# A change to a kernel

A Trainium2 kernel in raw Bass. Each change is traced through the code before it is run; then its result is given, and at the end why.

## The inputs

From the reference program:

~~~python
D_MODEL = 1024
BATCH = 1
SEQ = 256
DEPTH = 2
DN_HEADS = 8
DN_HEAD_DIM = 128
DN_WIDTH = DN_HEADS * DN_HEAD_DIM
DN_CONV = 4
DN_CHUNK = 64
SWA_Q_HEADS = 16
SWA_KV_HEADS = 2
SWA_HEAD_DIM = 64
SWA_GROUP = SWA_Q_HEADS // SWA_KV_HEADS
SWA_WIDTH = SWA_Q_HEADS * SWA_HEAD_DIM
SWA_KV_WIDTH = SWA_KV_HEADS * SWA_HEAD_DIM
WINDOW = 128
SWA_BLOCK = 128
ROPE_THETA = 500000.0
ROPE_DIM = SWA_HEAD_DIM // 4
D_FF = 2816
FFN_CONV = 3
EPS = 1e-6
IN_SIZES = (3 * DN_WIDTH, DN_WIDTH, DN_HEADS, DN_HEADS, SWA_WIDTH, SWA_KV_WIDTH, SWA_KV_WIDTH, D_MODEL, D_MODEL)
IN_TOTAL = 4 * DN_WIDTH + 2 * DN_HEADS + SWA_WIDTH + 2 * SWA_KV_WIDTH + 2 * D_MODEL
ATT_HEADS = 8
ATT_HEAD_DIM = 64
ATT_WIDTH = ATT_HEADS * ATT_HEAD_DIM
IDX_HEADS = 4
IDX_DIM = 64
TOPK_MAX = 256
Q_BLOCK = 128
M_HEADS = 4
M_HEAD_DIM = 128
M_WIDTH = M_HEADS * M_HEAD_DIM
CHUNK = 128
CONV_K = 4
ROPE_THETA_2 = 10000.0
_drawn_inputs = setup_inputs
def setup_inputs(seed=0):
    out = dict(first_inputs(seed))
    for name, value in second_inputs(seed + 1).items():
        if name != "x":
            out[name + "_2"] = value
    return out
def setup_inputs(seed=0):
    import zlib
    import numpy as np
    out = dict(_drawn_inputs(seed))
    spreads = {}
    factors = {'norm_mix': 2.865,
     'dn_norm': 3.683,
     'swa_q_norm': 8.0,
     'swa_k_norm': 8.0,
     'ffn_conv_b': 3.102,
     'ffn1_norm_2': 4.249,
     'mix_norm_2': 2.928,
     'conv_b_2': 25.696,
     'q_norm_2': 8.0,
     'k_norm_2': 8.0,
     'm_norm_2': 6.422,
     'ffn2_norm_2': 6.161}
    for name, (base, spread) in spreads.items():
        noise = np.random.default_rng([zlib.crc32(name.encode()), seed]).standard_normal(out[name].shape)
        drawn = base * np.exp(spread * noise) if base else spread * noise
        out[name] = jnp.asarray(drawn.astype(out[name].dtype))
    for name, factor in factors.items():
        out[name] = (out[name] * factor).astype(out[name].dtype)
    return out
~~~

## The kernel

This version passes the check below. Parts that the changes do not touch are left out, as marked.

~~~python
from contextlib import ExitStack
import numpy as np
import concourse.bass as bass
from concourse import mybir
F32 = mybir.dt.float32
I32 = mybir.dt.int32
F32R = mybir.dt.float32r
ALU = mybir.AluOpType
ACT = mybir.ActivationFunctionType
AXX = mybir.AxisListType.X
P = 128
T = 256
D = 1024
KT = D // P
LAYERS = 2
# ... lines 16 to 24 left out
NS = 3
TOPK = T // 4
# ... lines 27 to 41 stand in the diff
    c[:, C_IDENT:C_IDENT + P] = i == j
    c[:, C_ONES:C_ONES + P] = 1.0
    c[:, C_TRIU:C_TRIU + P] = i <= j
    c[:, C_BLK:C_BLK + P] = (i // 64) == (j // 64)
    for at, half in ((C_PERM1, 8), (C_PERM2, 32)):
        m = np.zeros((P, P), np.float32)
        for base in (0, 64):
            for r in range(half):
                m[base + r + half, base + r] = -1.0
# ... lines 51 to 59 stand in the diff
    c[:, C_SIN2:C_SIN2 + T] = np.sin(ang)
    c[:, C_SWA:C_SWA + P] = np.where(j <= i, 0.0, NEG)
    c[:, C_SWA + P:C_SWA + 2 * P] = np.where(j > i, 0.0, NEG)
    c[:, C_SWA + 2 * P:C_SWA + 3 * P] = np.where(j <= i, 0.0, NEG)
    c[:, C_CAUS:C_CAUS + P] = np.where(j <= i, 0.0, NEG)
    c[:, C_CAUS + 2 * P:C_CAUS + 3 * P] = np.where(j <= i, 0.0, NEG)
    inv1 = (500000.0 ** (-np.arange(8, dtype=np.float32) / np.float32(8))).astype(np.float32)
    lane = np.arange(P) % 64
    c[:, C_COL + COL_EPS] = EPS
    c[:, C_COL + COL_QS] = np.log(128.0 ** -0.5)
# ... lines 70 to 75 stand in the diff
VC = dict(ffn_conv=0, ffn_conv_b=66)
VD = dict(ffn1_norm_2=0, mix_norm_2=8, ffn2_norm_2=16, conv_w_2=24, conv_b_2=56, q_norm_2=64, k_norm_2=65, m_norm_2=66)
# ... lines 78 to 85 left out
SIDE = [(0, 2), (0, 3)] + [(0, i) for i in range(8, 24)] + [(1, i) for i in range(24)]
def side_after(chunks):
    even = lambda chunks_, loads: [i * chunks_ // loads for i in range(loads)]
    at = {}
# ... lines 90 to 128 left out
def build(nc, a, out):
# ... lines 130 to 149 left out
    R = {key: r for r, key in enumerate(k for k in turns if k[0] not in unbanked)}
    with ExitStack() as ctx:
        def sb(name, *shape, dt=F32):
            return ctx.enter_context(nc.sbuf_tensor(name, list(shape), dt))
        bank = [ctx.enter_context(nc.psum_tensor(f"bank{i}", [P, 512], F32)) for i in range(8)]
        L, B = bank[0:2], bank[2:8]
        LV = [b[:, :].rearrange("p (m t) -> p m t", m=2) for b in L]
# ... lines 157 to 162 left out
        ccol = sb("ccol", P, KT)
        modc = sb("modc", P, 48)
        scol = sb("scol", P, 16)
        cosr = sb("cosr", P, T)
        sinr = sb("sinr", P, T)
# ... lines 168 to 183 left out
        acc = sb("acc", P, 2, D)
        acc_at = nc.sbuf_base - 4 * 2 * D
        side = [sb(f"side{i}", P, 2 * D) for i in range(2)]
        def ar(at, *shape):
            n = int(np.prod(shape))
            v = arena[:, at:at + n]
            if len(shape) == 2:
                return v.rearrange("p (a b) -> p a b", a=shape[0])
            if len(shape) == 3:
                return v.rearrange("p (a b c) -> p a b c", a=shape[0], b=shape[1])
            return v
        qkv = ar(0, 24, T)
# ... lines 196 to 201 stand in the diff
        CV, RV = ar(10240, 2, 512), ar(11264, 2, 512)
        T1, TU, TL = ar(16384, 2, 512), ar(17408, 2, 512), ar(18432, 2, 512)
        flat = lambda v: v.rearrange("p a b -> p (a b)")
        RSQ = [flat(gab[:, 2 * j:2 * j + 2, :]) for j in range(4)] + [flat(gbb[:, 4:6, :])]
        rtmp = flat(gbb[:, 6:8, :])
        xin2 = ar(6144, 2, D)
# ... lines 208 to 214 left out
        XV = ar(11264, 2, 512)
# ... lines 216 to 238 left out
        IT = zf[:, 1152:1920].rearrange("p (a b) -> p a b", a=2)
# ... lines 240 to 253 left out
        def k(at, n=P):
            return K[:, at:at + n]
        def col(i):
            return K[:, C_COL + i:C_COL + i + 1]
        ident, ones = k(C_IDENT), k(C_ONES)
        def vc(tile, l, row):
            return vcol[:, VT[tile, l], row:row + 1]
        VT = {(t_, l): (3 * l + t_ if t_ < 3 else 6 + l) for t_ in range(4) for l in range(LAYERS)}
        def bcast(v, n):
# ... lines 263 to 268 stand in the diff
        x_landed = sem("x_landed")
        k_landed = sem("k_landed")
# ... lines 271 to 276 left out
        mod_summed = sem("mod_summed")
        head_sum_done = sem("head_sum_done")
        decay_sums = sem("decay_sums")
# ... lines 280 to 286 stand in the diff
        step_done = sem("step_done")
        osum_done = sem("osum_done")
        rope_sum = sem("rope_sum")
        rope_turned = sem("rope_turned")
# ... lines 291 to 310 left out
        side_landed = [ctx.enter_context(nc.semaphore(f"side_landed{i}")) for i in range(2)]
        side_summed = sem("side_summed")
# ... lines 313 to 335 left out
        d_gcc = sem("d_gcc")
        d_coef = sem("d_coef")
# ... lines 338 to 343 stand in the diff
        rope_added = sem("rope_added")
        rows_masked = sem("rows_masked")
# ... lines 346 to 375 left out
        w_copied = sem("w_copied")
        in_copied = sem("in_copied")
# ... lines 378 to 389 left out
        offdiag_ready = sem("offdiag_ready")
# ... lines 391 to 400 left out
        rope_squared = sem("rope_squared")
        w_landed = [ctx.enter_context(nc.semaphore(f"weights_landed{i}")) for i in range(NS)]
        v_chain, a_chain = vector_order, scalar_order
# ... lines 404 to 410 left out
        def release(key):
            kind, l, i = key
            if kind == "adr":
                return mod_ready, GROUPS.index((l, i)) + 1
            if kind == "qkv":
                return conv_done, 12 * l + i + 1
            if kind == "qk":
                return conv_scaled, 4 * l + i + 1
            if kind in ("aq", "qi"):
                return q_scaled, 3 * l + 2 * (kind == "qi") + i + 1
            if kind == "om":
                return om_scaled, 2 * l + i + 1
            if kind in ("swq", "z", "ga", "gb", "vm"):
                return in_copied, INC[key]
            if kind in ("dno", "swo"):
                return merged, 8 * l + 4 * (kind == "swo") + i + 1
            if kind == "wo":
                return x_done, X0["wo", l] + 2 * i + 2
            if kind == "out":
                return x_done, X0["out", l] + i + 1
            if kind == "ua":
                return fconv_done, FP * l + i + 1
            fi = {"ul": l, "g1": 2 + 2 * l, "u1": 2 + 2 * l, "g2": 3 + 2 * l, "u2": 3 + 2 * l}[kind]
            if kind[0] == "g":
                return gate_scaled, FP * (fi - 2) + i + 1
            return hidden_ready, FP * fi + i + 1
# ... lines 437 to 441 left out
        PLACE, PREV, last_in = {}, {}, {}
        for key in R:
            at = key[2] % 3 if key[0] == "qkv" else R[key] % 2
# ... lines 445 to 447 left out
        rope_bank = [L[1 - R["adr", l, 3] % 2] for l in range(LAYERS)]
# ... lines 449 to 462 left out
        for l in range(LAYERS):
            for tile, rows in ((0, VA), (1, VB), (2, VC), (3, VD)):
                for name, r0 in rows.items():
                    src = a[name][l]
                    if name in ("swa_q_norm", "swa_k_norm", "q_norm_2", "k_norm_2"):
                        src = src.rearrange("(a n) -> a n", a=1)
# ... lines 469 to 471 left out
                    if name == "conv_w_2":
                        src = src.rearrange("k a (j p) -> (k a j) p", p=P)
                    elif name == "m_norm_2":
                        pass
                    elif len(src.shape) == 2:
                        src = src.rearrange("k (j p) -> (k j) p", p=P)
# ... lines 478 to 480 left out
        for at, name, n in ((R_ALOG, "dn_a_log", 16), (R_DTB, "dn_dt_bias", 16), (R_SINK, "swa_sinks", 32), (R_GB, "gate_b_2", 16)):
# ... lines 482 to 486 left out
        KV_AHEAD = ((0,), (1, 2), (3,), ())
# ... lines 488 to 571 left out
        def _(pe):
# ... lines 573 to 676 left out
            def rope_turn_late(l, j):
                n = 5 * l + j
                pe.wait_ge(rope_normed, n + 1)
                if j:
                    pe.wait_ge(rope_added, n)
                else:
                    pe.wait_ge(rope_factor, 5 * l + 5)
                src = swq[:, 2 * j:2 * j + 2, :] if j < 4 else kd[:, :, :]
                mm(rope_bank[l][:, :], k(C_PERM1), src, start=True, stop=True).then_inc(rope_turned, 1)
                cnt["rn"] += 1
                cnt["rp"] += 1
# ... lines 688 to 715 left out
            def weigh(hh, n, store, v_of):
                banks = store[4]
                pe.wait_ge(probs_copied, n + 1)
                pair, nb = cnt["pv"] // 2, len(banks)
# ... lines 720 to 801 left out
            def last_down(kc, l, fi, summed):
                wh, wl = down_start(kc, l, FP - 1, fi)
                for u in range(4):
# ... lines 805 to 811 left out
                    if summed is not None and u >= 2:
                        sum_pair(summed, u - 2)
                if summed is not None:
                    sum_pair(summed, 2)
                    sum_pair(summed, 3)
# ... lines 817 to 842 stand in the diff
                    at = 2 * (c % 4) + m
                    for t in range(KT):
                        last = mm(L[r % 2][:, at:at + 1], w[:, t, m * P:(m + 1) * P], ccol[:, t:t + 1], start=(t == 0), stop=(t == KT - 1))
# ... lines 846 to 850 left out
            def reduce_start(g, made):
                r = R["adr", 0, g]
                for c in made:
                    for m in range(2):
                        at = 2 * (c % 4) + m
                        last = mm(L[r % 2][:, at:at + 1], acc[:, g, at * P:(at + 1) * P], ones[:, 0:1], start=True, stop=True)
                last.then_inc(mod_summed, 1)
            pe.wait_ge(c_landed, 48)
            tr(L[1][:, 0:KT], crow[0:KT, :], ident[0:KT, 0:KT]).then_inc(c_turned, 1)
# ... lines 860 to 870 left out
            for j in range(2):
                pe.wait_ge(side_landed[j], 16)
# ... lines 873 to 879 left out
            mm(B[2][:, T:2 * T], ones[0:1, :], posf[0:1, :], start=True, stop=True).then_inc(start_transposed, 1)
# ... lines 881 to 883 left out
            for l in range(LAYERS):
# ... lines 885 to 891 left out
                for i in range(4):
# ... lines 893 to 895 left out
                    for n in (8 * l + 2 * i, 8 * l + 2 * i + 1):
# ... lines 897 to 899 left out
                        mm(B[n % 2][:, :], ones, HSQ[:, n % 8, :], start=True, stop=True).then_inc(head_sum_done, 1)
                if l == 0:
                    pe.wait_ge(k_landed, 16)
# ... lines 903 to 909 stand in the diff
                for g in range(4):
# ... lines 911 to 917 stand in the diff
                    for j in range(4):
                        mm(B[b + 1][:, j * P:(j + 1) * P], qkv[:, 8 + h0 + j, tk], qkv[:, h0 + j, tk], start=True, stop=True)
                    for j in range(4):
# ... lines 921 to 936 stand in the diff
                        tr(for_k[:, j * P:(j + 1) * P], qkv[:, 8 + h0 + j, tk], ident)
# ... lines 938 to 997 stand in the diff
                    for j in range(4):
                        last = mm(B[hh][:, j * P:(j + 1) * P], Y[:, hh, j, :], VX[:, hh, j, :], start=True, stop=True)
                    last.then_inc(step_done, 1)
                for hh in range(2):
                    pe.wait_ge(y_updated, last_level + 3 + hh)
# ... lines 1003 to 1020 left out
                pe.wait_ge(rope_added, 5 * l + 5)
# ... lines 1022 to 1044 left out
            for l in range(LAYERS):
# ... lines 1046 to 1075 left out
                def index(hh):
                    if hh >= 2:
                        pe.wait_ge(index_read, 4 * l + hh - 1)
                    b, lo = B[hh % 2], 64 * (hh % 2)
                    kk = kd[lo:lo + 64, 1, :]
                    mm(b[:, 0:P], swq[lo:lo + 64, 4 + hh // 2, 0:P], kk[:, 0:P], start=True, stop=True)
                    mm(b[:, P:3 * P], swq[lo:lo + 64, 4 + hh // 2, P:T], kk, start=True, stop=True).then_inc(index_done, 1)
# ... lines 1083 to 1139 left out
        def _(dve):
            v = nc.vector
            count = [0]
            def then(*ins):
                for i in ins:
                    i.then_inc(v_chain, 1)
                count[0] += len(ins)
                dve.wait_ge(v_chain, count[0])
# ... lines 1148 to 1177 left out
                v.tensor_tensor(cols, L[R["adr", l, g] % 2][:, 0:KT], vcol[:, va, KT * g:KT * g + KT], ALU.add).then_inc(mod_ready, 1)
# ... lines 1179 to 1313 left out
            def attention_gated(l, last_copies):
# ... lines 1315 to 1322 left out
                def out_low(i):
                    dve.wait_ge(out_rounded, 4 * l + i + 1)
                    pair = slice(2 * i, 2 * i + 2)
# ... lines 1326 to 1407 left out
            for l in range(LAYERS):
# ... lines 1409 to 1429 left out
                v.tensor_tensor(sm2(0, 8), sm2(3, 8), over(nea[:, 8 * l:8 * l + 8], 2), ALU.mult).then_inc(d_glog, 1)
# ... lines 1431 to 1439 left out
                rope_piece = lambda j: swq[:, 2 * j:2 * j + 2, :] if j < 4 else kd[:, :, :]
                halves_of = lambda ap: ap.rearrange("p (m t) -> p m t", m=2)
                def rope_norm(j):
                    dve.wait_ge(rope_factor, 5 * l + j + 1)
# ... lines 1444 to 1458 stand in the diff
                f4 = lambda ap: ap.rearrange("p (a b) -> p a b", a=4)
                def exponents(g):
# ... lines 1461 to 1471 left out
                    v.tensor_tensor(tl, over(k(C_ML), 4), t1, ALU.subtract).then_inc(d_exponent, 1)
                def rows(g):
# ... lines 1474 to 1476 left out
                    then(v.tensor_tensor(QM[:, g, :, :], f4(B[b + 1][:, :]), f4(TU[:, g % 2, :]), ALU.mult),
                         v.tensor_tensor(LL[:, g, :, :], f4(B[b + 2][:, :]), bcast(beta[:, c, h0:h0 + 4], P), ALU.mult))
                    if c == 1:
# ... lines 1480 to 1505 stand in the diff
                    dve.wait_ge(kv_transposed, 4 * l + g + 1)
# ... lines 1507 to 1522 stand in the diff
                    for n in range(first, past):
                        dst, b = places[n]
                        dve.wait_ge(step_done, 12 * l + n + 1)
                        v.tensor_copy(dst, f4(B[b][:, :])).then_inc(step_copied, 1)
# ... lines 1527 to 1530 left out
                def split_merge(i):
                    dve.wait_ge(merge_rounded, 4 * l + i + 1)
                    pair = slice(2 * i, 2 * i + 2)
                    v.tensor_tensor(h_low[:, pair, :], mrg[:, pair, :], h_high[:, pair, :].bitcast(F32), ALU.subtract).then_inc(merge_split, 1)
                for i in range(4):
# ... lines 1536 to 1539 left out
                    v.tensor_tensor(mrg[:, 2 * i:2 * i + 2, :], LV[R[key] % 2], gab[:, 2 * i:2 * i + 2, :], ALU.mult).then_inc(merged, 1)
                for i in range(4):
# ... lines 1542 to 1547 left out
                    v.tensor_tensor(mrg[:, 2 * i:2 * i + 2, :], mrg[:, 2 * i:2 * i + 2, :], y2, ALU.add).then_inc(merged, 1)
# ... lines 1549 to 1551 left out
                for i in range(4):
# ... lines 1553 to 1555 left out
                    for m in range(2):
                        t = 2 * i + m
                        v.scalar_tensor_tensor(out=x[:, t, :], in0=LV[R[key] % 2][:, m, :], scalar=modc[:, 16 + t:17 + t],
                                                   in1=x[:, t, :], op0=ALU.mult, op1=ALU.add).then_inc(x_done, 1)
# ... lines 1560 to 1592 left out
            for l in range(LAYERS):
# ... lines 1594 to 1640 left out
                def index(hh):
                    dve.wait_ge(index_read, 4 * l + hh + 1)
                    ins = []
                    for c, cols in ((0, slice(0, P)), (1, slice(P, 3 * P))):
                        src, w = IT[:, hh % 2, cols], wi[:, c, hh:hh + 1]
                        if hh:
                            ins.append(v.scalar_tensor_tensor(out=IX[:, cols], in0=src, scalar=w, in1=IX[:, cols], op0=ALU.mult, op1=ALU.add))
                        else:
                            ins.append(v.tensor_scalar(IX[:, cols], src, w, None, ALU.mult))
                    then(ins[0])
                    ins[1].then_inc(index_added, 1)
                    dve.wait_ge(index_added, 4 * l + hh + 1)
# ... lines 1653 to 1735 left out
        def _(act):
            a_ = nc.scalar.activation
            count = [0]
            def then(*ins):
                for i in ins:
                    i.then_inc(a_chain, 1)
                count[0] += len(ins)
                act.wait_ge(a_chain, count[0])
# ... lines 1744 to 1830 left out
            def round_pair(store):
                high, banks = store[2], store[4]
                pair = pairs[0]
# ... lines 1834 to 1890 left out
            for l in range(LAYERS):
# ... lines 1892 to 1910 left out
                a_(kd[:, :, :], B[2][:, :].rearrange("p (g t) -> p g t", g=2), ACT.Copy).then_inc(in_copied, 1)
                vb = VT[1, l]
                for i in range(13):
# ... lines 1914 to 1916 left out
                    if l == 0 and i == 0:
                        act.wait_ge(start_v, 3)
                        then(a_(sinr[:, :], ta, ACT.Sin))
                        a_(cosr[:, :], tc_, ACT.Sin, bias=col(COL_HPI), scale=-1.0).then_inc(start_a, 1)
                    if i >= 1:
                        silu_of_conv(12 * l + i - 1, qkv[:, 2 * i - 2:2 * i, :])
                for i in range(4):
                    split(SI["z", l, i] + 2)
                    act.wait_ge(chunk_multiplied, M["z", l, i] + 1)
                    a_(zbuf[:, 2 * i:2 * i + 2, :], LV[R["z", l, i] % 2], ACT.Silu).then_inc(in_copied, 1)
                nc.scalar.preload_act_table_set("natural_log_exp_and_others")
                for i in range(4):
                    split(min(SI["swq", l, i] + 2, SI["swq", l, 3] + 1))
                    act.wait_ge(chunk_multiplied, M["swq", l, i] + 1)
                    a_(swq[:, 2 * i:2 * i + 2, :], LV[R["swq", l, i] % 2], ACT.Copy).then_inc(in_copied, 1)
# ... lines 1932 to 1938 left out
                for g in range(4):
# ... lines 1940 to 1943 left out
                        kcs = sm(8, 8)[:, 4 * g:4 * g + 4]
                        then(a_(kcs, kcs, ACT.Exp))
# ... lines 1946 to 1970 stand in the diff
                        for j in (2 * (i % 2), 2 * (i % 2) + 1):
                            a_(b[:, 2 * j:2 * j + 2, :], b[:, 2 * j:2 * j + 2, :], ACT.Sigmoid).then_inc(gates_ready, 1)
                    split(SI["dno", l, i] + 2)
                for i in range(4):
                    split(SI["swo", l, i] + 2)
                    act.wait_ge(merged, 8 * l + 4 + i + 1)
                    a_(h_high[:, 2 * i:2 * i + 2, :], mrg[:, 2 * i:2 * i + 2, :], ACT.Copy).then_inc(merge_rounded, 1)
# ... lines 1978 to 1990 left out
            for l in range(LAYERS):
# ... lines 1992 to 2018 left out
                def values_out(i):
                    key = ("vm", l, i)
                    split(SI[key] + 3)
                    src = LV[R[key] % 2].rearrange("p c (h e) -> p c h e", h=2)
# ... lines 2023 to 2088 left out
        def _(pool):
            g_ = nc.gpsimd
            def rope_squares(pieces, squares):
                for j, src, ready, n in pieces:
                    pool.wait_ge(ready, n)
                    g_.tensor_tensor(squares[j].rearrange("p (m t) -> p m t", m=2), src, src, ALU.mult).then_inc(rope_squared, 1)
            pooled = [0]
            def then(*ins):
                for i in ins:
                    i.then_inc(pool_order, 1)
                pooled[0] += len(ins)
                pool.wait_ge(pool_order, pooled[0])
            def side_sum(j):
                n = GROUPS.index((SIDE[j][0], SIDE[j][1] // 4))
                pool.wait_ge(side_landed[j % 2], 16 * (j // 2 + 1))
                if n >= 2:
                    pool.wait_ge(mod_summed, n - 1)
# ... lines 2106 to 2110 left out
                g_.tensor_tensor(acc[:, n % 2, c0:c0 + 256], w[:, 0, :], w[:, 1, :], ALU.add).then_inc(side_summed, 1)
            pool.wait_ge(c_ready, 1)
            pool.wait_ge(k_landed, 16)
            for l in range(LAYERS):
                for i in range(8):
# ... lines 2116 to 2122 left out
                    g_.tensor_tensor(HSQ[:, i, :].rearrange("p (m t) -> p m t", m=2), qq, qq, ALU.mult).then_inc(head_squared, 1)
                for n in range(8 * l, 8 * l + 8):
                    i = n % 8
                    pool.wait_ge(head_factor, n + 1)
# ... lines 2127 to 2141 stand in the diff
                    g_.tensor_tensor(OSQ[:, i, :].rearrange("p (m t) -> p m t", m=2), o, o, ALU.mult).then_inc(out_squared, 1)
                pool.wait_ge(mod_summed, 6 * l + 4)
# ... lines 2144 to 2166 left out
~~~

## The check

Each version is built for the chip and then run in the instruction-level simulator with its race detector on. The run must end, and the outputs must be finite and agree with the reference within bounds. A version can fail by a data race, a semaphore race, a deadlock, NaN or inf, wrong values, a read of memory that it has not written, or a refusal by the build. The simulator fills memory that was never written with NaN and refuses most reads of bytes that still belong to an earlier tile. The race detector takes semaphore waits and drains, with what follows from them, as order. Queue order serves between TensorE's matmuls and transposes, except in the row-tile case below; on another engine it does not order a compute instruction's write after an earlier compute instruction's read, whatever the distance. It also counts as data races, when nothing orders them, two engines on one PSUM bank and 32-partition quadrant, reads included; two matmuls from different row tiles of one tiling mode into one bank and quadrant; and two Pool instructions in which different Q7 cores both read or both write the same 16 partitions, the cores being counted from each operand's start partition. A wait on an engine's compute instruction covers its earlier compute instructions. Most reads of SBUF or PSUM bytes last written under another tensor's name are refused, padding included.

## Change 1, to the kernel above

~~~diff
--- before.py
+++ after.py
@@ -27,15 +27,16 @@
 C_IDENT, C_ONES, C_TRIU, C_BLK, C_PERM1, C_PERM2 = (i * P for i in range(6))
 C_MU = 6 * P
 C_LV = 7 * P
-LEVELS = 7
-C_COS2 = C_LV + LEVELS * P
+BLOCK = 16
+LEVELS = (4, 5)
+C_COS2 = C_LV + len(LEVELS) * P
 C_SIN2 = C_COS2 + T
 C_CAUS = C_SIN2 + T
 C_SWA = C_CAUS + 2 * P
 C_ML = C_CAUS
 C_COL = C_SWA + 3 * P
-COL_EPS, COL_QS, COL_INV, COL_HPI, COL_ONE, COL_KS = range(6)
-C_ALL = C_COL + 8
+COL_EPS, COL_QS, COL_INV, COL_HPI, COL_ONE, COL_KS, COL_LOW, COL_HIGH, COL_MLOW, COL_MHIGH = range(10)
+C_ALL = C_COL + 10
 def shape_constants():
     c = np.zeros((P, C_ALL), np.float32)
     i, j = np.arange(P)[:, None], np.arange(P)[None, :]
@@ -51,9 +52,9 @@
                 m[base + r, base + r + half] = 1.0
         c[:, at:at + P] = m
     c[:, C_MU:C_MU + P] = np.where(j >= i, 0.0, NEG)
-    for s in range(LEVELS):
+    for n, s in enumerate(LEVELS):
         w = 1 << s
-        c[:, C_LV + s * P:C_LV + (s + 1) * P] = (i // (2 * w) == j // (2 * w)) & (i // w % 2 == 1) & (j // w % 2 == 0)
+        c[:, C_LV + n * P:C_LV + (n + 1) * P] = (i // (2 * w) == j // (2 * w)) & (i // w % 2 == 1) & (j // w % 2 == 0)
     inv2 = (10000.0 ** (-np.arange(32, dtype=np.float32) / np.float32(32))).astype(np.float32)
     ang = (np.arange(T, dtype=np.float32)[None, :] * inv2[np.arange(P) % 32][:, None]).astype(np.float32)
     c[:, C_COS2:C_COS2 + T] = np.cos(ang)
@@ -70,6 +71,9 @@
     c[:, C_COL + COL_INV] = np.where(lane < 16, inv1[lane % 8], 0.0)
     c[:, C_COL + COL_HPI] = np.pi / 2
     c[:, C_COL + COL_ONE] = 1.0
+    second = (np.arange(P) % 32 >= BLOCK).astype(np.float32)
+    c[:, C_COL + COL_LOW], c[:, C_COL + COL_HIGH] = 1.0 - second, second
+    c[:, C_COL + COL_MLOW], c[:, C_COL + COL_MHIGH] = second - 1.0, -second
     return c
 VA = dict(b_ada=0, norm_mix=48, norm_ffn=56, dn_norm=64, swa_q_norm=65, swa_k_norm=66)
 VB = dict(dn_conv=0)
@@ -196,6 +200,9 @@
         QM, LL, LO = ar(6144, 4, 4, P), ar(8192, 4, 4, P), ar(10240, 4, 4, P)
         Y, YT, W = ar(12288, 4, 4, P), ar(14336, 4, 4, P), ar(16384, 4, 4, P)
         KX, VX = ar(18432, 4, 4, P), ar(20480, 4, 4, P)
+        gathered, turned_blocks = ar(20480, 512), ar(20992, 512)
+        inverse, product = ar(21504, BLOCK, BLOCK), ar(21760, 256)
+        spread, spread_turned = ar(22016, 512), ar(22528, 512)
         QD = gbb[:, 0:4, :].rearrange("p (g a) (c t) -> p g (a c) t", g=2, c=2)
         U, S1, WT, oT = ar(8192, 4, 4, P), ar(14336, 2, 4, P), ar(16384, 2, 4, P), ar(10240, HD, T)
         OSQ = ar(12288, 4, 512)
@@ -263,6 +270,14 @@
             return v.unsqueeze(2).to_broadcast([P, v.shape[1], n])
         def over(v, n):
             return v.unsqueeze(1).to_broadcast([P, n, v.shape[1]])
+        def block_rows(g, q):
+            rows_of = slice(32 * q, 32 * q + 32)
+            to = gathered[rows_of, :].rearrange("p (c s m) -> p s c m", c=BLOCK, s=2)[:, :, :, 4 * g:4 * g + 4]
+            return to, LL[rows_of, g, :, rows_of].rearrange("p j (s c) -> p s c j", s=2)
+        def block_place(q):
+            rows_of = slice(32 * q, 32 * q + 32)
+            to = Y.rearrange("p g j t -> p (g j) t")[rows_of, :, rows_of].rearrange("p m (s r) -> p m s r", s=2)
+            return to, spread_turned[rows_of, :].rearrange("p (r s m) -> p m s r", r=BLOCK, s=2)
         def sem(name):
             return ctx.enter_context(nc.semaphore(name))
         inputs_landed = sem("inputs_landed")
@@ -280,7 +295,6 @@
         prep_done = sem("prep_done")
         winv_done = sem("winv_done")
         yinv_done = sem("yinv_done")
-        yt_first = sem("yt_first")
         yt_turned = sem("yt_turned")
         yt_copied = sem("yt_copied")
         kv_transposed = sem("kv_transposed")
@@ -338,6 +352,10 @@
         d_exponent = sem("d_exponent")
         d_rows = sem("d_rows")
         y_updated = sem("y_updated")
+        y_zeroed = sem("y_zeroed")
+        blocks_gathered = sem("blocks_gathered")
+        blocks_inverted = sem("blocks_inverted")
+        mod_copied = sem("mod_copied")
         kv_ready = sem("kv_ready")
         step_copied = sem("step_copied")
         rope_normed = sem("rope_normed")
@@ -817,26 +835,26 @@
             def mod_reduce(l, g):
                 n = GROUPS.index((l, g))
                 pe.wait_ge(side_summed, 4 * n - 2)
-                if PREV["adr", l, g] is not None:
+                if g == 3:
+                    pe.wait_ge(mod_copied, 2 * l + 2)
+                elif PREV["adr", l, g] is not None:
                     pe.wait_ge(*release(PREV["adr", l, g]))
                 for m in range(KT):
                     last = mm(L[R["adr", l, g] % 2][:, m:m + 1], acc[:, n % 2, m * P:(m + 1) * P], ones[:, 0:1], start=True, stop=True)
                 last.then_inc(mod_summed, 1)
-            def mod_whole(l, c):
-                j, g = SIDE.index((l, c)), c // 4
-                r = R["adr", l, g]
-                if c % 4 == 0:
-                    pe.wait_ge(*release(PREV["adr", l, g]))
-                pe.wait_ge(side_landed[j % 2], 16 * (j // 2 + 1))
-                w = side[j % 2][:, :].rearrange("p (t n) -> p t n", t=KT)
-                for m in range(2):
-                    at = 2 * (c % 4) + m
+            def mod_pair(l, pair):
+                r = R["adr", l, 3]
+                if pair == 0:
+                    pe.wait_ge(*release(PREV["adr", l, 3]))
+                else:
+                    pe.wait_ge(mod_copied, 2 * l + 1)
+                for half in range(2):
+                    j = SIDE.index((l, 12 + 2 * pair + half))
+                    pe.wait_ge(side_landed[j % 2], 16 * (j // 2 + 1))
+                    w = side[j % 2][:, :].rearrange("p (t n) -> p t n", t=KT)
                     for t in range(KT):
-                        last = mm(L[r % 2][:, at:at + 1], w[:, t, m * P:(m + 1) * P], ccol[:, t:t + 1], start=(t == 0), stop=(t == KT - 1))
-                last.then_inc(side_summed, 1)
-                if c % 4 == 3:
-                    pe.wait_ge(side_summed, j + 1)
-                    mm(L[r % 2][:, KT:KT + 1], ident, ones[:, 0:1], start=True, stop=True).then_inc(mod_summed, 1)
+                        last = mm(L[r % 2][:, half * T:(half + 1) * T], ccol[:, t:t + 1].to_broadcast([P, P]), w[:, t, :], start=(t == 0), stop=(t == KT - 1))
+                    last.then_inc(side_summed, 1)
             def weigh_start(c, w, used):
                 r = R["adr", 0, c // 4]
                 for m in range(2):
@@ -903,7 +921,6 @@
                 pe.wait_ge(d_glog, l + 1)
                 glog = sm2(0, 8)
                 mm(B[5][:, 0:16], k(C_TRIU), sm(0), start=True, stop=True).then_inc(decay_sums, 1)
-                mod_whole(l, 12)
                 pe.wait_ge(head_normed, 8 * l + 8)
                 pe.wait_ge(silu_done, 12 * l + 12)
                 pe.wait_ge(d_gcc, l + 1)
@@ -911,7 +928,6 @@
                     c, h0, b = g // 2, 4 * (g % 2), 3 * (g % 2)
                     tk = slice(c * P, c * P + P)
                     if g >= 2:
-                        mod_whole(l, 11 + g)
                         pe.wait_ge(d_rows, 4 * l + g - 1)
                     for j in range(4):
                         mm(B[b][:, j * P:(j + 1) * P], glog[:, c, h0 + j:h0 + j + 1].to_broadcast([P, P]), k(C_TRIU), start=True, stop=True)
@@ -921,16 +937,17 @@
                         last = mm(B[b + 2][:, j * P:(j + 1) * P], qkv[:, 8 + h0 + j, tk], qkv[:, 8 + h0 + j, tk], start=True, stop=True)
                     last.then_inc(prep_done, 1)
                     rope_sum_late(l, g)
-                mod_whole(l, 15)
                 rope_sum_late(l, 4)
+                mod_pair(l, 0)
+                mod_pair(l, 1)
                 def kv_turn(g):
                     c, h0 = g // 2, 4 * (g % 2)
                     tk = slice(c * P, c * P + P)
                     for_k, for_v = (B[3], B[5]) if g % 2 == 0 else (B[0], B[1])
                     if g == 0:
-                        pe.wait_ge(yt_copied, 4 * (LEVELS - 2) * (l + 1))
+                        pe.wait_ge(yt_copied, 12 * (l + 1))
                     if g == 1:
-                        pe.wait_ge(w_copied, 4 * (LEVELS - 1) * (l + 1))
+                        pe.wait_ge(w_copied, 12 * (l + 1))
                     if g >= 2:
                         pe.wait_ge(kv_ready, 4 * l + g - 1)
                     for j in range(4):
@@ -938,60 +955,70 @@
                     for j in range(4):
                         last = tr(for_v[:, j * P:(j + 1) * P], qkv[:, 16 + h0 + j, tk], ident)
                     last.then_inc(kv_transposed, 1)
-                def turned_back(s, g):
-                    tn = 4 * ((LEVELS - 2) * l + s - 1) + g
-                    pe.wait_ge(y_updated, 4 * (LEVELS * l + s) + g + 1)
-                    if s > 1 or g >= 2:
-                        pe.wait_ge(yt_copied, tn - 1)
+                def turned_back(k_, g):
+                    n = 12 * l + 4 * k_ + g
+                    pe.wait_ge(y_updated, 16 * l + 4 + (4 * (k_ - 1) + g + 1 if k_ else 0))
+                    if k_ or g >= 2:
+                        pe.wait_ge(yt_copied, n - 1)
                     for j in range(4):
-                        last = tr(B[3 + 2 * (g % 2)][:, j * P:(j + 1) * P], Y[:, g, j, :], ident)
+                        b_ = B[3 + 2 * (g % 2)]
+                        if k_ < 2:
+                            last = tr(b_[:, j * P:(j + 1) * P], Y[:, g, j, :], ident)
+                        else:
+                            last = tr(b_[0:64, j * 64:(j + 1) * 64], Y[0:64, g, j, 0:64], ident[0:64, 0:64])
                     last.then_inc(yt_turned, 1)
-                for s in range(LEVELS):
+                def offdiag_times(k_, g):
+                    n = 12 * l + 4 * k_ + g
+                    if k_ < 2:
+                        pe.wait_ge(offdiag_ready, 8 * l + 4 * k_ + g + 1)
+                    pe.wait_ge(y_updated, 16 * l + 4 + (4 * (k_ - 1) + g + 1 if k_ else 0))
+                    if k_ or g >= 2:
+                        pe.wait_ge(w_copied, n - 1)
+                    for j in range(4):
+                        if k_ < 2:
+                            last = mm(B[g % 2][:, j * P:(j + 1) * P], LO[:, g, j, :], Y[:, g, j, :], start=True, stop=True)
+                        else:
+                            last = mm(B[g % 2][0:64, j * 64:(j + 1) * 64], LL[64:P, g, j, 0:64], Y[64:P, g, j, 64:P], start=True, stop=True)
+                    last.then_inc(winv_done, 1)
+                def inverse_times(k_, g):
+                    n = 12 * l + 4 * k_ + g
+                    pe.wait_ge(w_copied, n + 1)
+                    pe.wait_ge(yt_copied, n + 1)
+                    if k_ or g >= 2:
+                        pe.wait_ge(y_updated, 16 * l + 4 + 4 * k_ + g - 1)
+                    for j in range(4):
+                        b_ = B[2 + 2 * (g % 2)]
+                        if k_ < 2:
+                            last = mm(b_[:, j * P:(j + 1) * P], YT[:, g, j, :], W[:, g, j, :], start=True, stop=True)
+                        else:
+                            last = mm(b_[0:64, j * 64:(j + 1) * 64], YT[0:64, g, j, 0:64], W[0:64, g, j, 0:64], start=True, stop=True)
+                    last.then_inc(yinv_done, 1)
+                turned_back(0, 0)
+                turned_back(0, 1)
+                offdiag_times(0, 0)
+                offdiag_times(0, 1)
+                for g in (2, 3):
+                    turned_back(0, g)
+                    offdiag_times(0, g)
+                for k_ in range(3):
+                    if k_:
+                        for g in range(4):
+                            offdiag_times(k_, g)
+                            if g == 0:
+                                turned_back(k_, 3)
+                    else:
+                        mod_reduce(l, 3)
+                    rope_turn_late(l, 2 * k_)
                     for g in range(4):
-                        n = 4 * (LEVELS * l + s) + g
-                        wn = 4 * ((LEVELS - 1) * l + s - 1) + g
-                        pe.wait_ge(offdiag_ready, n + 1)
-                        if s == 0 and g >= 2:
-                            pe.wait_ge(y_updated, n - 1)
-                        if s == 0 and g < 2:
-                            pe.wait_ge(d_rows, 4 * l + 3)
-                        if s == 1:
-                            pe.wait_ge(y_updated, 4 * LEVELS * l + min(g + 3, 4))
-                        if s > 1:
-                            pe.wait_ge(y_updated, n - 3)
-                        if s > 1 or (s == 1 and g >= 2):
-                            pe.wait_ge(w_copied, wn - 1)
-                        for j in range(4):
-                            if s == 0:
-                                last = tr(B[g % 2][:, j * P:(j + 1) * P], LO[:, g, j, :], ident)
-                            else:
-                                last = mm(B[g % 2][:, j * P:(j + 1) * P], LO[:, g, j, :], Y[:, g, j, :], start=True, stop=True)
-                        last.then_inc(winv_done, 1)
-                        if s >= 2 and g == 0:
-                            turned_back(s - 1, 3)
-                    if s >= 2:
-                        rope_turn_late(l, s - 2)
-                    for g in range(4):
-                        if s == 0:
-                            continue
-                        n = 4 * (LEVELS * l + s) + g
-                        wn = 4 * ((LEVELS - 1) * l + s - 1) + g
-                        for other in KV_AHEAD[g] if s == LEVELS - 1 else ():
+                        for other in KV_AHEAD[g] if k_ == 2 else ():
                             kv_turn(other)
-                        pe.wait_ge(w_copied, wn + 1)
-                        if s == 1:
-                            pe.wait_ge(yt_first, 4 * l + g + 1)
-                        if s > 1:
-                            pe.wait_ge(yt_copied, 4 * ((LEVELS - 2) * l + s - 2) + g + 1)
-                        if s > 1 or g >= 2:
-                            pe.wait_ge(y_updated, n - 1)
-                        for j in range(4):
-                            last = mm(B[2 + 2 * (g % 2)][:, j * P:(j + 1) * P], YT[:, g, j, :], W[:, g, j, :], start=True, stop=True)
-                        last.then_inc(yinv_done, 1)
-                        if s < LEVELS - 1 and g >= 1:
-                            turned_back(s, g - 1)
+                        inverse_times(k_, g)
+                        if k_ < 2 and g >= 1:
+                            turned_back(k_ + 1, g - 1)
+                        if k_ < 2 and g == 2:
+                            rope_turn_late(l, 2 * k_ + 1)
                 pe.wait_ge(kv_ready, 4 * l + 4)
-                last_level = 4 * (LEVELS * (l + 1) - 1)
+                last_level = 16 * l + 12
                 base = 12 * l
                 for hh in range(2):
                     pe.wait_ge(y_updated, last_level + hh + 1)
@@ -1444,15 +1471,13 @@
                     w = vc(0, l, VA["swa_q_norm"] if j < 4 else VA["swa_k_norm"])
                     v.scalar_tensor_tensor(out=rope_piece(j), in0=rope_piece(j), scalar=w, in1=halves_of(RSQ[j]),
                                            op0=ALU.mult, op1=ALU.mult).then_inc(rope_normed, 1)
-                def rope_mix(j, g):
-                    if g == 1:
-                        dve.wait_ge(rope_turned, 5 * l + j + 1)
-                        then(v.tensor_tensor(halves_of(rtmp), halves_of(rope_bank[l][:, :]), over(sinr[:, :], 2), ALU.mult))
-                    if g == 2:
-                        then(v.tensor_tensor(rope_piece(j), rope_piece(j), over(cosr[:, :], 2), ALU.mult))
-                    if g == 3:
-                        v.tensor_tensor(rope_piece(j), rope_piece(j), halves_of(rtmp), ALU.add).then_inc(rope_added, 1)
-                        dve.wait_ge(rope_added, 5 * l + j + 1)
+                def rope_turned_in(j):
+                    dve.wait_ge(rope_turned, 5 * l + j + 1)
+                    then(v.tensor_tensor(halves_of(rtmp), halves_of(rope_bank[l][:, :]), over(sinr[:, :], 2), ALU.mult))
+                    then(v.tensor_tensor(rope_piece(j), rope_piece(j), over(cosr[:, :], 2), ALU.mult))
+                def rope_added_in(j):
+                    v.tensor_tensor(rope_piece(j), rope_piece(j), halves_of(rtmp), ALU.add).then_inc(rope_added, 1)
+                    dve.wait_ge(rope_added, 5 * l + j + 1)
                 turned[0] += 5
                 factored[0] += 5
                 gcc, beta, nbe, kc = sm2(5, 8), sm2(4, 8), sm2(7, 8), sm(8, 8)
@@ -1480,26 +1505,41 @@
                         qd = QD[:, g - 2, :, :]
                         then(v.tensor_tensor(qd, qd, qkv[:, h0:h0 + 4, P:T], ALU.mult))
                     v.tensor_tensor(LL[:, g, :, :], LL[:, g, :, :], f4(TL[:, g % 2, :]), ALU.mult).then_inc(d_rows, 1)
-                def first_turned(g):
-                    dve.wait_ge(offdiag_ready, 4 * LEVELS * l + g + 1)
-                    v.tensor_tensor(YT[:, g, :, :], over(ident, 4), LO[:, g, :, :], ALU.subtract).then_inc(yt_first, 1)
-                def first_level(g):
-                    dve.wait_ge(winv_done, 4 * LEVELS * l + g + 1)
-                    v.tensor_tensor(Y[:, g, :, :], over(ident, 4), f4(B[g % 2][:, :]), ALU.subtract).then_inc(y_updated, 1)
+                def gather_last():
+                    dve.wait_ge(d_rows, 4 * l + 4)
+                    then(*[v.tensor_copy(*block_rows(3, q)) for q in range(4)])
+                def invert_blocks():
+                    dve.wait_ge(blocks_gathered, 3 * l + 3)
+                    then(v.transpose(turned_blocks, gathered))
+                    ct = turned_blocks.rearrange("p (c h r) -> p c h r", c=BLOCK, h=2)
+                    then(v.tensor_scalar(inverse, ct[:, :, 1, :], col(COL_MHIGH), None, ALU.mult))
+                    then(v.scalar_tensor_tensor(out=inverse, in0=ct[:, :, 0, :], scalar=col(COL_MLOW), in1=inverse, op0=ALU.mult, op1=ALU.add))
+                    v.memset(ar(21504, BLOCK * BLOCK)[:, 0:BLOCK * BLOCK:BLOCK + 1], 1.0).then_inc(v_chain, 1)
+                    count[0] += 1
+                    for j in range(1, BLOCK - 1):
+                        n = BLOCK - 1 - j
+                        part = product.rearrange("p (c r) -> p c r", c=BLOCK)[:, 0:j, 0:n]
+                        row = inverse[:, j, j + 1:BLOCK].unsqueeze(1).to_broadcast([P, j, n])
+                        then(v.tensor_tensor(part, row, inverse[:, 0:j, j].unsqueeze(2).to_broadcast([P, j, n]), ALU.mult))
+                        then(v.tensor_tensor(inverse[:, 0:j, j + 1:BLOCK], inverse[:, 0:j, j + 1:BLOCK], part, ALU.add))
+                    wide_rows = spread.rearrange("p (r h c) -> p r h c", r=BLOCK, h=2)
+                    by_row = inverse.rearrange("p c r -> p r c")
+                    then(v.tensor_scalar(wide_rows[:, :, 0, :], by_row, col(COL_LOW), None, ALU.mult),
+                         v.tensor_scalar(wide_rows[:, :, 1, :], by_row, col(COL_HIGH), None, ALU.mult))
+                    v.transpose(spread_turned, spread).then_inc(blocks_inverted, 1)
+                    dve.wait_ge(blocks_inverted, l + 1)
+                    dve.wait_ge(y_zeroed, l + 1)
+                    for q in range(2):
+                        v.tensor_copy(*block_place(q)).then_inc(y_updated, 1)
                 for g in range(5):
                     if g < 4:
                         exponents(g)
                     if g >= 1:
                         rows(g - 1)
-                    if g == 2:
-                        first_turned(0)
-                        first_turned(1)
-                first_turned(2)
-                first_level(0)
-                first_level(1)
-                first_turned(3)
-                first_level(2)
-                first_level(3)
+                gather_last()
+                invert_blocks()
+                rope_norm(0)
+                rope_norm(1)
                 def scaled_kv(g):
                     c, h0 = g // 2, 4 * (g % 2)
                     for_k, for_v = (B[3], B[5]) if g % 2 == 0 else (B[0], B[1])
@@ -1507,16 +1547,24 @@
                     kcf = kc[:, h0:h0 + 4] if c == 0 else nbe[:, 1, h0:h0 + 4]
                     then(v.tensor_tensor(KX[:, g, :, :], f4(for_k[:, :]), bcast(kcf, P), ALU.mult))
                     v.tensor_tensor(VX[:, g, :, :], f4(for_v[:, :]), bcast(beta[:, c, h0:h0 + 4], P), ALU.mult).then_inc(kv_ready, 1)
-                for s in range(1, LEVELS):
+                for k_ in range(3):
                     for g in range(4):
-                        for other in KV_AHEAD[g] if s == LEVELS - 1 else ():
+                        for other in KV_AHEAD[g] if k_ == 2 else ():
                             scaled_kv(other)
-                        dve.wait_ge(yinv_done, 4 * ((LEVELS - 1) * l + s - 1) + g + 1)
-                        v.tensor_tensor(Y[:, g, :, :], Y[:, g, :, :], f4(B[2 + 2 * (g % 2)][:, :]), ALU.subtract).then_inc(y_updated, 1)
-                        if s >= 2:
-                            rope_mix(s - 2, g)
-                        if s < LEVELS - 1 and g == 3:
-                            rope_norm(s - 1)
+                        dve.wait_ge(yinv_done, 12 * l + 4 * k_ + g + 1)
+                        if k_ < 2:
+                            v.tensor_tensor(Y[:, g, :, :], Y[:, g, :, :], f4(B[2 + 2 * (g % 2)][:, :]), ALU.subtract).then_inc(y_updated, 1)
+                        else:
+                            v.tensor_tensor(Y[0:64, g, :, 64:P], Y[0:64, g, :, 64:P], f4(B[2 + 2 * (g % 2)][0:64, 0:256]), ALU.subtract).then_inc(y_updated, 1)
+                        if g == 0:
+                            rope_turned_in(2 * k_)
+                        if g == 1:
+                            rope_added_in(2 * k_)
+                        if g in (1, 2) and (k_, g) != (1, 2) and k_ < 2:
+                            rope_norm(2 * k_ + g + 1)
+                        if g == 3 and k_ < 2:
+                            rope_turned_in(2 * k_ + 1)
+                            rope_added_in(2 * k_ + 1)
                 places = [(U[:, 0], 0), (U[:, 1], 1), (WT[:, 0], 2), (WT[:, 1], 3), (S1[:, 0], 4), (S1[:, 1], 5), (oT[:, 0:4, 0:P], 0),
                           (oT[:, 4:8, 0:P], 1), (U[:, 2], 2), (U[:, 3], 3), (oT[:, 0:4, P:T], 4), (oT[:, 4:8, P:T], 5)]
                 def copy_steps(first, past):
@@ -1946,25 +1994,56 @@
                     else:
                         then(a_(QD[:, g - 2, :, :], B[3 * (g % 2)][:, :].rearrange("p (a b) -> p a b", a=4), ACT.Exp))
                     a_(tl, tl, ACT.Exp).then_inc(d_exp, 1)
+                    if g:
+                        act.wait_ge(d_rows, 4 * l + g)
+                        for q in range(4):
+                            ins = a_(*block_rows(g - 1, q), ACT.Copy)
+                        ins.then_inc(blocks_gathered, 1)
                     for j in range(g, g + 1 + (g == 3)):
                         act.wait_ge(rope_sum, 5 * l + j + 1)
                         rsqrt(RSQ[j], rope_bank[l][:, :], 1.0 / 64, 0.0, rope_factor)
                         sums[0] += 1
-                def copy_back(s, g):
-                    act.wait_ge(yt_turned, 4 * ((LEVELS - 2) * l + s - 1) + g + 1)
-                    a_(YT[:, g, :, :], B[3 + 2 * (g % 2)][:, :].rearrange("p (a b) -> p a b", a=4), ACT.Copy).then_inc(yt_copied, 1)
-                for s in range(1, LEVELS):
-                    for g in range(4):
-                        n = 4 * (LEVELS * l + s) + g
-                        act.wait_ge(winv_done, n + 1)
-                        if s >= 2:
-                            act.wait_ge(yinv_done, 4 * ((LEVELS - 1) * l + s - 1) + g - 3)
+                def copy_mod(pair):
+                    act.wait_ge(side_summed, 24 * l + 8 + 2 * pair)
+                    a_(acc[:, 1, 512 * pair:512 * pair + 512], L[R["adr", l, 3] % 2][:, :], ACT.Copy, scale=1.0 / P).then_inc(mod_copied, 1)
+                def copy_back(k_, g):
+                    act.wait_ge(yt_turned, 12 * l + 4 * k_ + g + 1)
+                    src = B[3 + 2 * (g % 2)]
+                    if k_ < 2:
+                        a_(YT[:, g, :, :], src[:, :].rearrange("p (a b) -> p a b", a=4), ACT.Copy).then_inc(yt_copied, 1)
+                    else:
+                        a_(YT[0:64, g, :, 0:64], src[0:64, 0:256].rearrange("p (a b) -> p a b", a=4), ACT.Copy).then_inc(yt_copied, 1)
+                def copy_w(k_, g):
+                    act.wait_ge(winv_done, 12 * l + 4 * k_ + g + 1)
+                    if k_:
+                        act.wait_ge(yinv_done, 12 * l + 4 * (k_ - 1) + g + 1)
+                    if k_ < 2:
                         a_(W[:, g, :, :], B[g % 2][:, :].rearrange("p (a b) -> p a b", a=4), ACT.Copy).then_inc(w_copied, 1)
-                        if s >= 2 and g == 0:
-                            copy_back(s - 1, 3)
-                    for g in range(3):
-                        if s < LEVELS - 1:
-                            copy_back(s, g)
+                    else:
+                        a_(W[0:64, g, :, 0:64], B[g % 2][0:64, 0:256].rearrange("p (a b) -> p a b", a=4), ACT.Copy).then_inc(w_copied, 1)
+                copy_mod(0)
+                act.wait_ge(blocks_inverted, l + 1)
+                act.wait_ge(y_zeroed, l + 1)
+                for q in (2, 3):
+                    to, of = block_place(q)
+                    a_(to, of, ACT.Copy).then_inc(y_updated, 1)
+                copy_back(0, 0)
+                copy_back(0, 1)
+                copy_w(0, 0)
+                copy_w(0, 1)
+                for g in (2, 3):
+                    copy_back(0, g)
+                    copy_w(0, g)
+                copy_mod(1)
+                for k_ in range(3):
+                    if k_:
+                        for g in range(4):
+                            copy_w(k_, g)
+                            if g == 0:
+                                copy_back(k_, 3)
+                    if k_ < 2:
+                        for g in range(3):
+                            copy_back(k_ + 1, g)
                 attention_gated(l)
                 for i in range(4):
                     for b in (gab, gbb)[i // 2:i // 2 + 1]:
@@ -2127,15 +2206,14 @@
                     qq = qkv[:, 2 * i:2 * i + 2, :]
                     g_.tensor_tensor(qq, qq, RV[:, n % 2, :].rearrange("p (m t) -> p m t", m=2), ALU.mult).then_inc(head_normed, 1)
                 rope_squares([(j, swq[:, 2 * j:2 * j + 2, :], in_copied, INC["swq", l, j]) for j in range(4)] + [(4, kd[:, :, :], in_copied, INC["s1", l, 0])], RSQ)
-                for s in range(LEVELS):
+                g_.memset(Y[:, :, :, :], 0.0).then_inc(y_zeroed, 1)
+                for k_ in range(len(LEVELS)):
                     for g in range(4):
-                        if s == 0:
+                        if k_ == 0:
                             pool.wait_ge(d_rows, 4 * l + g + 1)
                         else:
-                            pool.wait_ge(winv_done, 4 * (LEVELS * l + s - 1) + g + 1)
-                        if s == 1:
-                            pool.wait_ge(yt_first, 4 * l + g + 1)
-                        g_.tensor_tensor(LO[:, g, :, :], LL[:, g, :, :], over(k(C_LV + s * P), 4), ALU.mult).then_inc(offdiag_ready, 1)
+                            pool.wait_ge(winv_done, 12 * l + g + 1)
+                        g_.tensor_tensor(LO[:, g, :, :], LL[:, g, :, :], over(k(C_LV + k_ * P), 4), ALU.mult).then_inc(offdiag_ready, 1)
                 pool.wait_ge(step_copied, 12 * l + 12)
                 for i in range(4):
                     o = oT[:, 2 * i:2 * i + 2, :]
~~~

### Trace

**1. Hunks.**
- Constants: `LEVELS = (4, 5)`, `BLOCK = 16`, four mask columns, `C_ALL = C_COL + 10`.
- Arena views: `gathered` 20480, `turned_blocks` 20992, `inverse` 21504, `product` 21760, `spread` 22016, `spread_turned` 22528–23039.
- `block_rows`, `block_place`: strided views of `LL`, `gathered`, `Y`.
- Semaphores: `yt_first` removed; `y_zeroed`, `blocks_gathered`, `blocks_inverted`, `mod_copied` added.
- TensorE: `mod_whole` becomes `mod_pair`; `mod_reduce(l, 3)` is new; three rounds `k_` on `B[0..5]`.
- VectorE: `gather_last`, `invert_blocks`, split rope steps.
- ScalarE: gathers, `copy_mod`, two `block_place` copies, `copy_back`, `copy_w`.
- GpSimd: `memset(Y)`, two mask levels into `LO`.

**2. Space.** The highest old view printed, `VX`, ends at 22528; `spread_turned` ends at 23040. The size of `arena` is left out.

**3. Counts per layer.** `y_updated`: 2 (VectorE) + 2 (ScalarE) + 12 = 16, agreeing with `last_level = 16 * l + 12`. `winv_done`, `yinv_done`, `yt_turned`, `yt_copied` and `w_copied` give 12 each; `offdiag_ready` gives 8; `blocks_gathered` 3 (g = 1, 2, 3). Two engines increment `y_updated`, but values 1–3 are never waited on. Value 5 needs `yinv_done`, which follows TensorE's wait for 4, so 4 means all four placements.

**4. `side_summed` in `copy_mod`.** `SIDE` has 2 + 16 entries for layer 0, so index(0,12) = 6 and index(1,12) = 30. Pair 0 ends at 8 and 32, pair 1 at 10 and 34, matching `24 * l + 8 + 2 * pair`. `mod_reduce(0, 3)` has `side_summed >= 4n − 2`; for 10 this needs n = 3, and `GROUPS` is left out.

**5. Do all queues advance through round 0?** TensorE `mod_pair(l, 1)` waits for `mod_copied` 1. ScalarE `copy_mod(0)` precedes its `blocks_inverted` wait, so it is met. `copy_mod(1)` follows `copy_w(0, 3)`, and `mod_reduce(l, 3)` follows `offdiag_times(0, 3)`, so no cycle forms. `rope_turn_late(l, 0)` needs `rope_norm(0)`, which VectorE issues straight after `invert_blocks`.

**6. Rope order.** TensorE turns: j=0 before round 0, j=1 after `inverse_times(0,2)`, j=2 before round 1, j=3 after (1,2), j=4 before round 2. VectorE norms: 2k+g+1 gives 2 at (0,1), 3 at (0,2), 4 at (1,1); (1,2) is excluded. Adds: 0 at (0,1), 1 at (0,3), 2 at (1,1), 3 at (1,3), 4 at (2,1). Turn j waits for `rope_added` j, which needs only `yinv_done` values already issued. In round 2, `rope_added_in(3)` at (1,3) precedes `scaled_kv(0)`, so turn 4 is released. The sequence runs to its end.

**7. In-place inversion, VectorE against itself.** The diagonal `memset` increments `v_chain` with `count[0] += 1` and no wait. At j=1 the product reads `inverse[1, 2:16]` and `inverse[0, 1]`, both off the diagonal, and its `then` waits for the raised count before anything else runs. Flat offsets 18–31 and 1 avoid multiples of 17. The diagonal is first read by `by_row`, long after that wait. At j=14, n=1: `part` is [14, 1], within `product`'s [16, 16].

**8. Arithmetic.** After the 32×32 transposes, partition 16s+m of quadrant q holds matrix m, half s; half `h = s` of the rows is the diagonal block, chosen by `COL_MLOW`/`COL_MHIGH`. Then `inverse[c, r] = −L[r, c]`, and the loop accumulates path products, giving (I+L)⁻¹ stored transposed. `spread_turned[h·16+c, (r, s, m)]` lands at `Y[32q+16h+c, 32q+16s+r]`, zero where h ≠ s. So `Y` is upper triangular, as the old first level `I − LOᵀ` was. Round 2: `LL[64:, 0:64]ᵀ · Y[64:, 64:]` forms W, `YT[0:64, 0:64]ᵀ · W` is subtracted from `Y[0:64, 64:]`, the correct block update. The printed algebra is consistent.

**9. Who owned the new views before?** `gathered`/`turned_blocks` overlay `VX` (and nothing of `T1/TU/TL`, 16384–19455). `VX` is written by `scaled_kv` later on VectorE, behind waits that follow `blocks_inverted`. ScalarE's gather for layer 1 follows `d_rows`, long after layer 0's readers. `W` overlays `T1`, `TU`; `copy_w(0,0)` follows `blocks_inverted`, hence every `rows`.

**10. `memset(Y)` on GpSimd.** It has no wait of its own. `Y` is 12288–14335. `RV` is 11264–12287, adjacent but disjoint. `XV`, `CV` and `xin2` are also below 12288. `OSQ` shares 12288, read by TensorE in the previous layer, which precedes this layer's `head_factor` waits through TensorE order. The place of `HSQ` is left out; its readers finish before `head_factor`, which GpSimd waits on through n = 8l+7 before the memset, and GpSimd's own writes of it precede those reads.

**11. `LO` against its readers.** Level 0 writes `LO` (10240–12287, over `CV`, `RV`) after `d_rows`, which follows TensorE's `head_normed` wait. Level 1 waits `winv_done >= 12l+g+1`, the matmul that read `LO[g]` at level 0; this also orders GpSimd's two writes.

**12. PSUM banks in round 0.** `turned_back(0, 0/1)` writes `B[3]`, `B[5]`, and `offdiag_times` writes `B[0]`, `B[1]`, after `y_updated` 4, which follows `gather_last`'s `d_rows` 4 and ScalarE's `d_exp` reads. Reuse waits `yt_copied >= n−1`: for (0,2), 1 is the copy of (0,0), same bank. `inverse_times(1,0)` waits `y_updated` 7, the update (0,2) that read `B[2]`. Write-after-read on `Y[g]`: the update waits `yinv_done`, which follows the TensorE reads in queue order; `turned_back(k,3)` precedes `inverse_times(k,3)`. `YT[g]` rewritten by `copy_back(k+1,g)` follows `yt_turned`, issued after `inverse_times(k,g)`.

**13. Different row tiles into one bank?** `offdiag_times(2, g)` takes operands from partitions 64–127 into `B[0]`/`B[1]`; `turned_back(2, g)` and `inverse_times(2, g)` take 0–63 into `B[3]`/`B[5]` and `B[2]`/`B[4]`. The Trainium skill's page "PSUM — Partial Sum Buffer" forbids unsynchronised row tiles on one bank; here each bank sees one row tile. `kv_turn(0)` waits `yt_copied` 12, `kv_turn(1)` waits `w_copied` 12.

**14. The `L` banks.** `rope_bank[l]` is `L[1 − R%2]`, the other bank from `mod_pair`'s. `mod_pair(1)` and `mod_reduce(l,3)` overwrite only after `mod_copied`. Each partition holds the full sum; scaling by 1/128 and summing 128 partitions restores it.

**15. `acc[:, 1]` written by `copy_mod`.** `mod_reduce` reads `acc[:, n % 2]`; n = 3 gives slot 1, and layer 1 agrees if n = 9, consistent with 4·9−2 = 34. The earlier reader of slot 1 is a TensorE reduce that precedes `mod_pair` in queue order, covered by `side_summed`. GpSimd's next `side_sum` follows `mod_summed >= 6l+4`, which `mod_reduce(l,3)` now increments in place of the removed dummy matmul; VectorE's wait for it is left out.

**16. Operands.** `block_rows` views have three free dims, with input and output on the same 32 partitions. VectorE transposes are SBUF to SBUF. The Trainium skill does not say whether a zero-step stationary operand is accepted; it stays within its partition row. The round-2 subtraction has one SBUF and one PSUM input.

**17. Forecast.** No fault follows from the printed lines. The riskiest new access is the unwaited `memset(Y)` and the two-engine placement after it, closed by `wait_ge(y_zeroed, l + 1)` on both engines and `y_updated >= 16l+4` on TensorE. Remaining risk lies in left-out layouts and the arena size. A pass is expected.

Verdict before the run: it passes the check (chance of passing: 62 in 100).

### Result

The version passed the check. It also gave the right result on a Trainium2 chip.

## Why change 1 passed

A near version failed with a data race:

~~~text
RaceCondition: Serialization hazard (Pool instruction with Q7 core 2 reading SBUF partitions 32-47 then Pool instruction with Q7 core 0 reading SBUF partitions 32-47): the earlier instruction is Pool instruction #46 and engine Pool is only synchronized with Pool instructions through #42 when the current instruction issues; two Q7 cores both reading, or both writing, the same 16 SBUF partitions at the same time can corrupt data and hang the Pool engine (seen on trn2 hardware). Make the Pool engine wait for the earlier instruction's completion before it issues the current one.
Earlier instruction:
[cut]
~~~

From that version to this one:

~~~diff
--- before.py
+++ after.py
@@ -1561,8 +1561,6 @@
                         if g == 1:
                             rope_added_in(2 * k_)
-                            if k_ < 2:
-                                rope_norm(2 * k_ + 2 + k_ % 2 * 0)
-                        if g == 2 and k_ < 2:
-                            rope_norm(2 * k_ + 3) if k_ == 0 else None
+                        if g in (1, 2) and (k_, g) != (1, 2) and k_ < 2:
+                            rope_norm(2 * k_ + g + 1)
                         if g == 3 and k_ < 2:
                             rope_turned_in(2 * k_ + 1)
@@ -1997,4 +1995,9 @@
                         then(a_(QD[:, g - 2, :, :], B[3 * (g % 2)][:, :].rearrange("p (a b) -> p a b", a=4), ACT.Exp))
                     a_(tl, tl, ACT.Exp).then_inc(d_exp, 1)
+                    if g:
+                        act.wait_ge(d_rows, 4 * l + g)
+                        for q in range(4):
+                            ins = a_(*block_rows(g - 1, q), ACT.Copy)
+                        ins.then_inc(blocks_gathered, 1)
                     for j in range(g, g + 1 + (g == 3)):
                         act.wait_ge(rope_sum, 5 * l + j + 1)
@@ -2205,9 +2208,4 @@
                 rope_squares([(j, swq[:, 2 * j:2 * j + 2, :], in_copied, INC["swq", l, j]) for j in range(4)] + [(4, kd[:, :, :], in_copied, INC["s1", l, 0])], RSQ)
                 g_.memset(Y[:, :, :, :], 0.0).then_inc(y_zeroed, 1)
-                for g in range(3):
-                    pool.wait_ge(d_rows, 4 * l + g + 1)
-                    for q in range(4):
-                        ins = g_.tensor_copy(*block_rows(g, q))
-                    ins.then_inc(blocks_gathered, 1)
                 for k_ in range(len(LEVELS)):
                     for g in range(4):
~~~

The fragile place is the gather by `block_rows`, whose operands cover only `slice(32 * q, 32 * q + 32)` of `LL`. The passing version runs it on ScalarE (`ins = a_(*block_rows(g - 1, q), ACT.Copy)`, behind `act.wait_ge(d_rows, 4 * l + g)`) and on VectorE (`gather_last`).

The deciding rule comes from the check's text and the message: two unordered Pool instructions race when different Q7 cores both read the same 16 partitions, with cores counted from each operand's start partition. The near version issued `g_.tensor_copy(*block_rows(g, q))` on GpSimd, where q = 1 starts at partition 32, so core 0 reads 32–47. A full-width operand gives those partitions to core 2. The message is cut, so the earlier instruction, #46, is only likely the last of `rope_squares`, and the later one may be the q = 1 copy. The `rope_squares` instructions and `memset(Y)` remain in the passing kernel, protected by being full-width: each core keeps its own partitions, as in the `LO` products.

The message reports the read-against-read hazard as seen on hardware. The near version was not shown run on a chip.

The trace in hindsight. The forecast was right. Steps 3, 5, 6 and 12 carried it, but no step tested the risk the near version exposes: that no GpSimd operand starts off partition 0.

Step 10's "`XV`, `CV` and `xin2` are also below 12288" is true: 11264+1024 = 12288, 10240+1024 = 11264 and 6144+2048 = 8192 all hold. Step 6 is inexact in placing turns j = 0, 2 and 4 before their rounds: each comes after that round's `offdiag_times` calls and before its `inverse_times` calls, which leaves the step's conclusion standing. 

Steps 2, 4, 10 and 15 rested on left-out lines: the `arena` size, `GROUPS`, the place of `HSQ`, and VectorE's `mod_summed` wait. The build and the correct chip result settle the arena size, the slot `n % 2`, and step 16's doubt about the broadcast `ccol` operand. Step 17 ranked `memset(Y)` as riskiest, ahead of the gather's engine.

To carry over. When a change adds copies on partition slices that start off 0, check which engine issues them.
